# A change to a kernel

A Trainium2 kernel in Tile. Each change is traced through the code before it is run; then its result is given, and at the end why.

## The inputs

From the reference program:

~~~python
D_MODEL = 1024
BATCH = 1
SEQ = 512
DEPTH = 1
GRID_W = 64
CTX_LEN = 256
SSD_HEAD_DIM = 64
SSD_INNER = D_MODEL
SSD_HEADS = SSD_INNER // SSD_HEAD_DIM
SSD_GROUPS = 4
SSD_STATE = 128
SSD_CHUNK = 128
D_CONV = 5
SSD_NORM_EPS = 1e-5
XBC_W = SSD_INNER + 2 * SSD_GROUPS * SSD_STATE
POOL_W = D_MODEL // 2
POOL_WINDOWS = (2, 4, 8, 16)
POOL_GROUPS = len(POOL_WINDOWS)
POOL_GW = POOL_W // POOL_GROUPS
GMLP_W = D_MODEL // 2
GMLP_GROUPS = 4
GMLP_GW = GMLP_W // GMLP_GROUPS
GMLP_CHUNK = 128
LN_EPS = 1e-5
N_BRANCH = 3
MOE_GROUPS = 4
EXPERTS_PER_GROUP = 4
N_EXPERTS = MOE_GROUPS * EXPERTS_PER_GROUP
MOE_TOP_K = 2
D_EXPERT = D_MODEL // 2
RMS_EPS = 1e-6
OFF_Z = 0
OFF_XBC = OFF_Z + SSD_INNER
OFF_DT = OFF_XBC + XBC_W
OFF_POOL = OFF_DT + 2 * SSD_HEADS
OFF_GMLP = OFF_POOL + POOL_W
OFF_GATE = OFF_GMLP + 2 * GMLP_W
PROJ_W = OFF_GATE + N_BRANCH * D_MODEL
kernel_name = 'hybrid_ssd_pool_gmlp_hmoe_dit'
F32 = jnp.float32
~~~

The reference program's inputs, by name, type and shape:

~~~text
x: float32 [1, 512, 1024]
c: float32 [1, 1024]
ctx: float32 [1, 256, 1024]
c_ctx: float32 [1024]
w_mod: float32 [1, 1024, 6144]
b_mod: float32 [1, 6144]
g_norm1: float32 [1, 1024]
g_norm2: float32 [1, 1024]
w_in: float32 [1, 1024, 7712]
conv_w: float32 [1, 5, 2048]
conv_b: float32 [1, 2048]
dt_bias: float32 [1, 2, 16]
a_log: float32 [1, 2, 16]
d_skip: float32 [1, 16]
ssd_norm_g: float32 [1, 1024]
pool_w: float32 [1, 4, 128, 128]
pool_scale: float32 [1, 512]
gmlp_ln_g: float32 [1, 512]
gmlp_ln_b: float32 [1, 512]
gmlp_ws: float32 [1, 4, 128, 128]
gmlp_bs: float32 [1, 4, 128]
w_br_ssd: float32 [1, 1024, 1024]
w_br_pool: float32 [1, 512, 1024]
w_br_gmlp: float32 [1, 512, 1024]
w_o: float32 [1, 1024, 1024]
w_rg: float32 [1, 1024, 4]
b_rg: float32 [1, 4]
w_re: float32 [1, 1024, 16]
b_re: float32 [1, 16]
w_e_in: float32 [1, 16, 1024, 1024]
w_e_out: float32 [1, 16, 512, 1024]
g_final: float32 [1024]
~~~

## The kernel

This version passes the check below. Parts that the changes do not touch are left out, as marked.

~~~python
from contextlib import ExitStack, nullcontext
import concourse.bass as bass
import concourse.tile as tile
from concourse import mybir
from concourse._compat import with_exitstack
FT = mybir.dt.float32
FR = mybir.dt.float32r
BF = mybir.dt.bfloat16
I32 = mybir.dt.int32
AF = mybir.ActivationFunctionType
OP = mybir.AluOpType
PSUM = bass.MemoryType.PSUM
DRAM = bass.MemoryType.DRAM
D = 1024
L = 512
LC = 256
KD = 8
NH = 16
NG = 4
NS = 128
HD = 64
NX = 16
DE = 512
OFF_XBC = 1024
OFF_DT = 3072
OFF_POOL = 3104
OFF_GMLP = 3616
OFF_GATE = 4640
PW = 7712
GW = 64
WINDOWS = (2, 4, 8, 16)
CW = 2 + LC + 2 + L + 2
NOV = 7
def dap(t, off, ap):
    return bass.AP(tensor=t.tensor, offset=t.offset + off, ap=ap)
@with_exitstack
def backbone_kernel(ctx: ExitStack, tc: tile.TileContext, x, c, ctxt, c_ctx, w_mod, b_mod, g_norm1,
# ... lines 38 to 41 left out
    V, S, G, T = nc.vector, nc.scalar, nc.gpsimd, nc.tensor
    def probe(name, t):
        if dbg is not None and name in dbg:
            nc.sync.dma_start(dbg[name], t)
    def pool(name, bufs=1, space=None, side="left"):
        kw = {"space": space} if space else {"reuse_waits": "tile"}
        return tc.tile_pool(name=name, bufs=bufs, **({"side": side} if space is None else {}), **kw)
    cst = ctx.enter_context(pool("cst"))
    drp = ctx.enter_context(pool("drp", space=DRAM))
    eod = drp.tile([2 * L, D], FT)
    rawp = ctx.enter_context(pool("rawp", 4))
    hip = ctx.enter_context(pool("hip", 3))
# ... lines 54 to 56 left out
    tmp = ctx.enter_context(pool("tmp", 3, PSUM))
    small = ctx.enter_context(pool("small", 2))
    def pacc(shape=None):
        return acc.tile(shape or [128, 512], FT, tag="acc", name="pacc")
    def ptmp(shape=None, dt=FT):
        return tmp.tile(shape or [128, 512], dt, tag="tmp", name="ptmp")
    more_hl = []
    nsplit = [0]
    lo_eng = [V]
    def split(raw, n, after=None):
        nsplit[0] += 1
        hp_, lp_ = more_hl if more_hl and nsplit[0] % 4 == 0 else (hip, lop)
        hi = hp_.tile([128, 1024], FR, tag="hi", name="hi")
        lo = lp_.tile([128, 1024], FR, tag="lo", name="lo")
        S.activation(hi[:, :n], raw[:, :n], AF.Copy)
        with tc.issue_after(after.ins) if after else nullcontext():
            lo_eng[0].tensor_tensor(lo[:, :n], raw[:, :n], hi[:, :n].bitcast(FT), op=OP.subtract)
        return hi, lo
    def unit(ap, k, n):
        raw = rawp.tile([128, 1024], FT, tag="raw", name="raw")
        nc.sync.dma_start(raw[:, :k * n].rearrange("p (k n) -> p k n", k=k), ap)
        hi, lo = split(raw, k * n)
        return (hi[:, :k * n].rearrange("p (k n) -> p k n", k=k),
                lo[:, :k * n].rearrange("p (k n) -> p k n", k=k))
    def cols(w, width, k0, k, c0, n):
        return dap(w, k0 * 128 * width + c0, [[width, 128], [128 * width, k], [1, n]])
    def mm3(ps, sh, sl, mh, ml, first, last):
        T.matmul(ps, lhsT=sh, rhs=mh, start=first, stop=False)
        T.matmul(ps, lhsT=sh, rhs=ml, start=False, stop=False)
        T.matmul(ps, lhsT=sl, rhs=mh, start=False, stop=last)
    def rsqrt(outt, ss, n, eps, sl):
        a, y, t = (small.tile([128, 8], FT, tag=f"rs{i}", name=f"rs{i}")[:, sl] for i in range(3))
        V.tensor_scalar(a, ss, 1.0 / n, eps, op0=OP.mult, op1=OP.add)
        S.activation(y, a, AF.Sqrt)
        V.reciprocal(y, y)
        V.tensor_tensor(t, y, y, op=OP.mult)
        V.tensor_tensor(t, t, a, op=OP.mult)
        V.tensor_scalar(t, t, -0.5, 1.5, op0=OP.mult, op1=OP.add)
        V.tensor_tensor(outt, y, t, op=OP.mult)
    def late_rows(stack, rd):
        ap_ = stack.enter_context(pool("lrow"))
        oner = ap_.tile([128, 4], FR)
        V.tensor_copy(oner, ones[:, 0:4])
        def block(b):
            a = ap_.tile([128, D], FT, tag="lacc", name="lacc")
            G.memset(a, 0.0)
            nc.sync.dma_start(a[0:1], dap(b_mod, (2 + b) * D, [[D, 1], [1, D]]))
            for k in range(KD):
                raw = rawp.tile([128, 1024], FT, tag="raw", name="raw")
                nc.sync.dma_start(raw, dap(w_mod, k * 128 * 6144 + (2 + b) * D, [[6144, 128], [1, D]]))
                V.scalar_tensor_tensor(a, raw, sc[:, k:k + 1], a, op0=OP.mult, op1=OP.add)
            hi, lo = split(a, D)
            r = ap_.tile([1, D], FT, name="lr", tag="lr")
            if b == 2:
                gn = ap_.tile([1, D], FT, name="gn2")
                nc.sync.dma_start(gn, dap(g_norm2, 0, [[D, 1], [1, D]]))
            for h in range(2):
                cs = slice(h * 512, (h + 1) * 512)
                pr = ptmp([4, 512])
                T.matmul(pr, lhsT=oner, rhs=hi[:, cs], start=True, stop=False)
                T.matmul(pr, lhsT=oner, rhs=lo[:, cs], start=False, stop=True)
                if b == 2:
                    V.scalar_tensor_tensor(r[:, cs], pr[0:1], 1.0, gn[:, cs], op0=OP.add, op1=OP.mult)
                else:
                    S.activation(r[:, cs], pr[0:1], AF.Copy)
            nc.sync.dma_start(rd[b:b + 1], r)
        return block
    def late_phase(dump):
        mgh, mgl, rowd = dump["mgh"], dump["mgl"], dump["rowd"]
        yp_, hcp = dump["yp_"], dump["hcp"]
        fin = ctx.enter_context(pool("fin"))
        x1 = fin.tile([128, 4, D], FT)
        g2b = fin.tile([128, D], FT)
        more_hl.extend(ctx.enter_context(pool(n)) for n in ("hip2", "lop2"))
        rt = ctx.enter_context(pool("rt"))
        h2d = drp.tile([L, D], FT)
        p6 = ExitStack()
        xp = p6.enter_context(pool("xp2", 2))
        oh = rt.tile([128, 4, 2, 16], FT)
        mb = rt.tile([128, 4, 16], BF)
        rk = rt.tile([128, 4, 16], FT)
        aux = rt.tile([128, 4, 16, 2], FR)
        wsp = rt.tile([128, 4, 16, 2], FR)
        ust = rt.tile([128, 128], BF)
        V.tensor_scalar(ust, jp, 0.0, None, op0=OP.is_gt)
        onb = rt.tile([128, 128], BF)
        V.memset(onb, 1.0)
        thr = rt.tile([128, 4, 4], FT)
# ... lines 145 to 147 left out
        iot = rt.tile([128, 128], FT)
        G.iota(iot, pattern=[[1, 128]], base=-10000, channel_multiplier=0, allow_small_or_imprecise_dtypes=True)
        tb = rt.tile([128, 4, 2], FT)
# ... lines 151 to 154 left out
        off2 = rt.tile([128, 2], FT)
        G.memset(off2[:, 0:1], 1024.0)
        G.memset(off2[:, 1:2], 2048.0)
        V.tensor_copy(aux[:, :, :, 0], tb[:, :, 0:1].to_broadcast([128, 4, 16]))
        g1b = xp.tile([128, D], FT, name="g1b", bufs=1)
        sh2b = xp.tile([128, D], FT, name="sh2b", bufs=1)
        gs2b = xp.tile([128, D], FT, name="gs2b", bufs=1)
        for i, r in enumerate((g1b, sh2b, gs2b, g2b)):
            nc.sync.dma_start(r, dap(rowd, i * D, [[0, 128], [1, D]]))
        mcol = rt.tile([128, 2, KD], FT)
        for i in range(2):
            G.dma_start(mcol[:, i], dap(rowd, (1 + i) * D, [[1, 128], [128, KD]]))
        wrs = rt.tile([128, KD, 20], FT)
# ... lines 168 to 172 left out
        brs = rt.tile([128, 20], FT)
        V.tensor_tensor(brs, pb, brt, op=OP.add)
        s2 = rt.tile([128, 4, 2], FT)
        s3 = rt.tile([128, 4], FT)
        r2 = rt.tile([128, 4], FT)
        lgh = rt.tile([128, 4, 20], FT)
        lg = rt.tile([128, 4, 20], FT)
        h2 = [xp.tile([128, D], FT, name=f"h2{t}", bufs=1) for t in range(4)]
        junk = xp.tile([128, 512], BF, name="junk", bufs=1)
        def evac(t, h, po):
            cs = slice(h * 512, (h + 1) * 512)
            m = h2[t][:, cs]
            V.tensor_tensor(m, po, g1b[:, cs], op=OP.mult)
            V.tensor_tensor(x1[:, t, cs], x1[:, t, cs], m, op=OP.add)
            G.tensor_tensor(m, x1[:, t, cs], gs2b[:, cs], op=OP.mult)
            pt = ptmp([128, 4, 128])
            ht = xp.tile([128, 4, 128], FT, tag="ht", name="ht")
            for k in range(4):
                T.transpose(pt[:, k], x1[:, t, (h * 4 + k) * 128:(h * 4 + k + 1) * 128], ident)
            S.activation(ht, pt, AF.Copy)
            S.activation(junk, x1[:, t, cs], AF.Square, accum_out=s2[:, t, h:h + 1])
            pl = ptmp([128, 20])
            for k in range(4):
                T.matmul(pl, lhsT=ht[:, k], rhs=wrs[:, h * 4 + k], start=k == 0, stop=k == 3)
            if h == 0:
                S.activation(lgh[:, t], pl, AF.Copy)
                return
            V.tensor_tensor(lgh[:, t], lgh[:, t], pl, op=OP.add)
            V.tensor_tensor(s3[:, t:t + 1], s2[:, t, 0:1], s2[:, t, 1:2], op=OP.add)
            r = r2[:, t:t + 1]
            rsqrt(r, s3[:, t:t + 1], D, 1e-6, slice(t, t + 1))
            V.scalar_tensor_tensor(lg[:, t], lgh[:, t], r, brs, op0=OP.mult, op1=OP.add)
            m = h2[t][:, 0:512]
            S.activation(m, m, AF.Copy, scale=r)
            G.tensor_tensor(m, m, sh2b[:, 0:512], op=OP.add)
            m = h2[t][:, 512:D]
            V.scalar_tensor_tensor(m, m, r, sh2b[:, 512:D], op0=OP.mult, op1=OP.add)
            nc.sync.dma_start(h2d[t * 128:(t + 1) * 128], h2[t])
        def wo_unit(u, h):
            return unit(cols(w_o, D, u * 2, 2, h * 512, 512), 2, 512)
        def wo_mm(po, t, u, w):
            ts = slice(t * 128, (t + 1) * 128)
            for kk in range(2):
                k = u * 2 + kk
                mm3(po, mgh[:, k, ts], mgl[:, k, ts], w[0][:, kk], w[1][:, kk], k == 0, k == KD - 1)
        po = [pacc() for _ in range(4)]
        for u in range(4):
            w = wo_unit(u, 0)
            nc.sync.dma_start(x1[:, u], dap(x, u * 128 * D, [[D, 128], [1, D]]))
            for t in range(4):
                wo_mm(po[t], t, u, w)
        ws_ = [wo_unit(u, 1) for u in range(4)]
        for t in range(4):
# ... lines 226 to 236 left out
    def route(lg, oh, mb, rk, aux, wsp, ust, onb, thr, tb):
        AX = mybir.AxisListType.X
        def sm(shape, name):
            return small.tile([128] + shape, FT, tag=name, name=name, bufs=1)
        def b4(v):
            return v.unsqueeze(3).to_broadcast([128, 4, 4, 4])
# ... lines 243 to 247 left out
        V.tensor_reduce(r, c, axis=AX, op=OP.add)
        r5 = r.rearrange("p (t s) j -> p t s j", t=4)
# ... lines 250 to 263 left out
        def weights():
# ... lines 265 to 280 left out
            V.tensor_copy(wsp[:, :, :, 0], vv[:, :, 0])
            V.tensor_tensor(wsp[:, :, :, 1], vv[:, :, 0], wsp[:, :, :, 0].bitcast(FT), op=OP.subtract)
            probe("wt", wt)
        return weights
    def moe(q):
        rt, fin = q["rt"], q["fin"]
        rk, aux, wsp, iot, h2d, off2 = (q[n] for n in ("rk", "aux", "wsp", "iot", "h2d", "off2"))
        x1, g2b = q["x1"], q["g2b"]
        mb, oh, onb = q["mb"], q["oh"], q["onb"]
        raw2 = ctx.enter_context(pool("raw2", 14, side="right"))
        raw3 = ctx.enter_context(pool("raw3", side="right"))
        mp = ctx.enter_context(pool("mp"))
        xg4 = q["yp_"].tile([128, 4, D], FT, tag="y", name="xg4")
        xg = [xg4[:, i] for i in range(2)]
        G.memset(xg4[:, 0:2], 0.0)
        xhl = q["hcp"].tile([128, 4, KD, 128], FR, tag="h", name="xhl")
# ... lines 297 to 299 left out
        ring = [xg4[:, 2], xg4[:, 3]] + [raw3.tile([128, D], FT, name=f"r{i}") for i in range(7)]
        w1rows = w_e_in.rearrange("a e k n -> (a e k) n")
        w2rows = w_e_out.rearrange("a e k n -> (a e k) n")
        nraw = [0]
        chain = [None]
        def munit(e, k, out_w, widx):
            rows = w2rows if out_w else w1rows
            if widx is None:
                n = nraw[0] % 27
                nraw[0] += 1
                if n < 18:
                    p_, tag = (raw2, "raw2") if n < 14 else (rawp, "raw")
                    raw = p_.tile([128, 1024], FT, tag=tag, name=tag)
                else:
                    raw = ring[n - 18]
                r0 = e * (DE if out_w else D) + k * 128
                nc.sync.dma_start(raw, rows[r0:r0 + 128])
            else:
                raw = rawp.tile([128, 1024], FT, tag="raw", name="raw")
                c0 = k + (KD if out_w else 0)
                G.indirect_dma_start(out=raw, out_offset=None, in_=rows,
                                     in_offset=bass.IndirectOffsetOnAxis(ap=widx[:, c0:c0 + 1], axis=0))
            return split(raw, 1024, chain[0] if widx is None and nraw[0] <= 4 else None)
        def x_t(xgt):
            for h in range(2):
                pt = ptmp([128, 4, 128])
                for k in range(4):
                    T.transpose(pt[:, k], xgt[:, (h * 4 + k) * 128:(h * 4 + k + 1) * 128], ident)
                S.activation(xh[:, h * 4:h * 4 + 4], pt, AF.Copy)
                V.tensor_tensor(xl[:, h * 4:h * 4 + 4], pt, xh[:, h * 4:h * 4 + 4].bitcast(FT), op=OP.subtract)
        def e_in(e, widx=None):
            pg = [pacc(), pacc()]
            for k in range(KD):
                wh, wl = munit(e, k, False, widx)
                for h in range(2):
                    cs = slice(h * 512, (h + 1) * 512)
                    mm3(pg[h], xh[:, k], xl[:, k], wh[:, cs], wl[:, cs], k == 0, k == KD - 1)
            hid = mp.tile([128, 512], FT, tag="hid", name="hid")
            S.activation(hid, pg[0], AF.Silu)
            V.tensor_tensor(hid, hid, pg[1], op=OP.mult)
            return hid
        def hid_t(hid):
            pt = ptmp([128, 4, 128])
            for k in range(4):
                T.transpose(pt[:, k], hid[:, k * 128:(k + 1) * 128], ident)
            S.activation(hh, pt, AF.Copy)
            return hh, hl, V.tensor_tensor(hl, pt, hh.bitcast(FT), op=OP.subtract)
        def e_out(e, hhl, widx=None, w=None, halves=None):
            po = [pacc(), pacc()]
            if halves and w is None:
# ... lines 350 to 360 left out
            return po
        def scatter(eo, idx):
            return G.indirect_dma_start(out=eod[:, :], out_offset=bass.IndirectOffsetOnAxis(ap=idx, axis=0),
                                        in_=eo, in_offset=None, bounds_check=2 * L - 1, oob_is_err=False)
        def store(po, wcol, idx):
            eo = mp.tile([128, D], FT, tag="eo", name="eo")
            for h in range(2):
                cs = slice(h * 512, (h + 1) * 512)
                S.activation(eo[:, cs], po[h], AF.Copy, scale=wcol)
                G.tensor_tensor(eo[:, cs], eo[:, cs], g2b[:, cs], op=OP.mult)
            return scatter(eo, idx)
        idx = rt.tile([128, 2, NX], I32, name="idx")
        toki, rowi = idx[:, 0], idx[:, 1]
        wsl = rt.tile([128, NX], FT, name="wsl")
        def slots(e0, e1, w=None):
            px = ptmp([128, 2, 2, 2])
            for e in range(e0, e1):
                if e not in sels:
                    sels[e] = sel2[e % 2]
                    sel_i[e] = V.tensor_tensor(sels[e], iot[:, None, :].to_broadcast([128, 4, 128]),
                                    rk[:, :, e:e + 1].to_broadcast([128, 4, 128]), op=OP.is_equal)
                for n, what in enumerate((aux, wsp)):
                    if w is None or w == n:
                        for t in range(4):
                            T.matmul(px[:, n, e - e0], lhsT=sels[e][:, t], rhs=what[:, t, e], start=t == 0,
                                     stop=t == 3)
            es = slice(e0, e1)
            if w != 1:
                chain[0] = V.tensor_tensor(idx[:, :, es].rearrange("p a e -> p e a"), px[:, 0, :e1 - e0],
                                off2[:, None, :].to_broadcast([128, e1 - e0, 2]), op=OP.add)
            if w != 0:
                V.tensor_reduce(wsl[:, es], px[:, 1, :e1 - e0], axis=mybir.AxisListType.X, op=OP.add)
        sels, sel_i = {}, {}
        def gather(dst, idx):
            G.indirect_dma_start(out=dst, out_offset=None, in_=h2d[:, :],
                                 in_offset=bass.IndirectOffsetOnAxis(ap=idx, axis=0),
                                 bounds_check=L - 1, oob_is_err=False)
        for e in range(2):
            slots(e, e + 1, 0)
            gather(xg[e], toki[:, e:e + 1])
        with tc.issue_after(sel_i[1].ins):
            q["weights"]()
        for t in ring[2:]:
            V.tensor_copy(t[:, 0:1], xg[1][:, 0:1])
        x_t(xg[0])
        own = {}
        def own_rows(e):
            q_ = mp.tile([128, L], FT, tag="eg", name="tokens")
            tokf = rt.tile([128, 1], FT, name=f"tokf{e}")
            G.iota(q_, pattern=[[1, L]], base=0, channel_multiplier=0, allow_small_or_imprecise_dtypes=True)
            V.tensor_copy(tokf, toki[:, e:e + 1])
            sel = raw2.tile([128, L], FR, tag="raw2", name="own")
            V.tensor_scalar(sel, q_, tokf, None, op0=OP.is_equal)
            eh = raw2.tile([128, D], FR, tag="raw2", name="eh")
            el = raw2.tile([128, D], FR, tag="raw2", name="el")
            def half(h, po):
                cs = slice(h * 512, (h + 1) * 512)
                eg = mp.tile([128, 512], FT, tag="eg", name="eg")
                V.scalar_tensor_tensor(eg, po, wsl[:, e:e + 1], g2b[:, cs], op0=OP.mult, op1=OP.mult)
                S.activation(eh[:, cs], eg, AF.Copy)
                V.tensor_tensor(el[:, cs], eg, eh[:, cs].bitcast(FT), op=OP.subtract)
            def add(pt, t, cs, first):
                ts = slice(t * 128, (t + 1) * 128)
                T.matmul(pt, lhsT=sel[:, ts], rhs=eh[:, cs], start=first, stop=False)
                T.matmul(pt, lhsT=sel[:, ts], rhs=el[:, cs], start=False, stop=not first)
# ... lines 426 to 429 left out
        cnt, nov, inc, bas = (rt.tile([128, NX], FT, name=f"ov{i}") for i in range(4))
        V.tensor_copy(cnt, pc_)
        V.tensor_scalar(nov, cnt, 128.0, None, op0=OP.is_gt)
# ... lines 433 to 438 left out
        V.tensor_tensor(bas, inc, nov, op=OP.subtract)
        tot = rt.tile([1, 1], I32, name="tot")
        V.tensor_copy(tot, inc[0:1, 15:16])
        scat = []
        last = NX - 1
        hid = [None] * NX
        def out_step(e):
            sc_ = store(e_out(e, hid[e]), wsl[:, e:e + 1], rowi[:, e:e + 1])
            for o in scat:
                tc.declare_no_dep(sc_.ins, o.ins, reason="rows of other slots")
            scat.append(sc_)
        for e in range(last + 1):
            hid[e] = e_in(e)
            if e == 0:
                slots(0, 2, 1)
                slots(2, 4)
            if 1 < e + 2 < NX:
                gather(xg[e % 2], toki[:, e + 2:e + 3])
            if 2 * e + 4 < NX:
                slots(2 * e + 4, 2 * e + 6)
            if e < last:
                x_t(xg[(e + 1) % 2])
            if 0 < e < last:
                out_step(e - 1)
            hid[e] = hid_t(hid[e])
            if e == last - 1:
                own[e] = own_rows(e)
                e_out(e, hid[e], halves=own[e][1])
        sf = rt.tile([128, 4, 2], FT, name="sf")
        sv = rt.tile([128, 4], FT, name="sv")
        rf = rt.tile([128, 4], FT, name="rf")
        pre = rt.tile([128, 1], FT, name="pre")
        def add_rows(engs, after={}):
            for t in range(4):
                ev = [raw2.tile([128, D], FT, tag="raw2", name="ev") for _ in range(2)]
                for j in range(2):
                    nc.sync.dma_start(ev[j], dap(eod, (t * 256 + j) * D, [[2 * D, 128], [1, D]]))
                for j in range(2):
                    with tc.issue_after(after[engs[t]].ins) if engs[t] in after else nullcontext():
                        engs[t].tensor_tensor(x1[:, t], x1[:, t], ev[j], op=OP.add)
        def finish(t0, t1):
            rsqrt(rf[:, t0:t1], sv[:, t0:t1], D, 1e-6, slice(t0, t1))
            for t in range(t0, t1):
                o = raw2.tile([128, D], FT, tag="raw2", name="o")
                V.scalar_tensor_tensor(o, x1[:, t], rf[:, t:t + 1], gfb, op0=OP.mult, op1=OP.mult)
                nc.sync.dma_start(out[0, t * 128:(t + 1) * 128], o)
# ... lines 485 to 487 left out
        gfb = raw2.tile([128, D], FT, tag="raw2", name="gfb")
        nc.sync.dma_start(gfb, dap(g_final, 0, [[0, 128], [1, D]]))
        e_out(last, hid[last], w=w, halves=own[last][1])
        tc.keep_in_program_order(S.activation(pre, onb[:, 0:1], AF.Sqrt))
        for t in range(4):
            for h in range(2):
# ... lines 494 to 498 left out
                q_ = mp.tile([128, 512], FT, tag="hid", name="sq")
# ... lines 500 to 503 left out
        with tc.If(more > 0):
            zt = raw2.tile([128, D], FT, tag="raw2", name="zt")
# ... lines 506 to 508 left out
            it = rt.tile([128, 1], FT, name="it")
            V.memset(it, 0.0)
            i16 = rt.tile([128, NX], FT, name="i16")
            G.iota(i16, pattern=[[1, NX]], base=0, channel_multiplier=0, allow_small_or_imprecise_dtypes=True)
            wof = rt.tile([128, 12], FT, name="wof")
# ... lines 514 to 517 left out
            with tc.For_i(0, more, 1):
                ox = rt.tile([128, NX], FT, name="ox")
                oy = rt.tile([128, NX], FT, name="oy")
                o1 = rt.tile([128, 4], FT, name="o1")
# ... lines 522 to 527 left out
                rc = rt.tile([128, 4], FT, name="rc")
                au = rt.tile([128, 4, 4], FR, name="au")
                jj = rt.tile([128, 4, 16], FT, name="jj")
# ... lines 531 to 536 left out
                js = rt.tile([128, 4], FT, name="js")
# ... lines 538 to 546 left out
                ow = rt.tile([128, 1], FT, name="ow")
                ti = rt.tile([128, 2], I32, name="oti")
                V.tensor_tensor(ti, px[:, 0:2], off2, op=OP.add)
                V.tensor_reduce(ow, px[:, 2:4], axis=mybir.AxisListType.X, op=OP.add)
                wf = rt.tile([128, 12], FT, name="wf")
                wi = rt.tile([128, 12], I32, name="wi")
# ... lines 553 to 560 left out
            for t in range(4):
                q_ = raw2.tile([128, D], FT, tag="raw2", name="sq")
                S.activation(q_, x1[:, t], AF.Square, accum_out=sv[:, t:t + 1])
            finish(0, 4)
    jp = cst.tile([128, 128], I32)
    G.iota(jp, pattern=[[1, 128]], base=0, channel_multiplier=-1)
    ident = cst.tile([128, 128], FT)
    V.tensor_scalar(ident, jp, 0.0, None, op0=OP.is_equal)
    mge = cst.tile([128, 128], FT)
    V.tensor_scalar(mge, jp, 0.0, None, op0=OP.is_ge)
    mle = cst.tile([128, 128], FT)
    V.tensor_scalar(mle, jp, 0.0, None, op0=OP.is_le)
    ones = cst.tile([128, 128], FT)
    V.memset(ones, 1.0)
    prow = rawp.tile([128, 1024], FT, tag="raw", name="prow")[:, :128]
# ... lines 576 to 584 left out
    crow = rawp.tile([128, 1024], FT, tag="raw", name="crow")[:80, :128]
# ... lines 586 to 589 left out
    pcol = cst.tile([128, 208], FT)
    V.tensor_copy(pcol[:, :76], pp0[:, :76])
    V.tensor_copy(pcol[:, 128:208], pp0[:, 128:208])
    sc = cst.tile([128, 16], FT)
    S.activation(sc, pcol[:, 0:16], AF.Silu)
    bsc1 = cst.tile([128, 8], FT)
    V.tensor_scalar(bsc1, pcol[:, 32:40], 1.0, None, op0=OP.add)
    dtb = cst.tile([128, 32], FT)
    G.dma_start(dtb, dap(dt_bias, 0, [[0, 128], [1, 32]]))
    aneg = cst.tile([128, 32], FT)
    G.dma_start(aneg, dap(a_log, 0, [[0, 128], [1, 32]]))
    dsk = cst.tile([128, 16], FT)
    G.dma_start(dsk, dap(d_skip, 0, [[0, 128], [1, 16]]))
    brt = cst.tile([128, 20], FT)
    G.dma_start(brt[:, 0:4], dap(b_rg, 0, [[0, 128], [1, 4]]))
    G.dma_start(brt[:, 4:20], dap(b_re, 0, [[0, 128], [1, 16]]))
    wrt = cst.tile([128, KD, 20], FT)
# ... lines 607 to 609 left out
    hcp = ctx.enter_context(pool("hcp"))
    hC = hcp.tile([128, 2, KD, LC], FR, tag="h", name="hC")
    hCh, hCl = hC[:, 0], hC[:, 1]
    htp = ph.enter_context(pool("htp"))
    hTh = htp.tile([128, KD, L], FR)
    hTl = htp.tile([128, KD, L], FR)
    gs = cst.tile([128, KD, 2], FT)
    sh = cst.tile([128, KD, 2], FT)
    cs4 = cst.tile([128, KD, 4], FR)
# ... lines 619 to 621 left out
    sel4 = cst.tile([4, 2], FT)
    V.tensor_tensor(sel4, ident[0:4, 0:2], ident[0:4, 2:4], op=OP.add)
    with ExitStack() as p1:
        xp = p1.enter_context(pool("xp"))
        f1p = p1.enter_context(pool("f1p", 2))
        xt = {}
        ss = cst.tile([128, 6], FT)
        rstd = cst.tile([128, 6], FT)
        def load_x(t):
            xi = xp.tile([128, D], FT, name=f"x{t}")
            src, off = (ctxt, t) if t < 2 else (x, t - 2)
            nc.sync.dma_start(xi, dap(src, off * 128 * D, [[D, 128], [1, D]]))
            xt[t] = xi
            sq = f1p.tile([128, D], FT, tag="sq", name="sq", bufs=1)
            S.activation(sq, xi, AF.Square, accum_out=ss[:, t:t + 1])
        def norm_x(t0, t1):
            rsqrt(rstd[:, t0:t1], ss[:, t0:t1], D, 1e-6, slice(t0, t1))
            for t in range(t0, t1):
                V.tensor_scalar(xt[t], xt[t], rstd[:, t:t + 1], None, op0=OP.mult)
        for hf in range(2):
            pm = [ptmp([4, 512]) for _ in range(2)]
            for k in range(KD):
                raw = rawp.tile([128, 1024], FT, tag="raw", name="raw")
# ... lines 645 to 659 left out
            mrow = f1p.tile([4, 2, 512], FT, tag="mrow", name="mrow")
# ... lines 661 to 667 left out
            def bc(c0):
                return pcol[:, c0 + hf * 4:c0 + hf * 4 + 4].unsqueeze(2).to_broadcast([128, 4, 2])
# ... lines 670 to 672 left out
            for j in range(hf * 4, hf * 4 + 4):
                for dst_h, dst_l, ts, q in ((hTh, hTl, range(2, 6), 0), (hCh, hCl, range(2), 1)):
# ... lines 675 to 678 left out
                    f = f1p.tile([128, 512], FT, tag="f", name="f")
# ... lines 680 to 682 left out
                    V.tensor_tensor(dst_l[:, j, :], f[:, :n], dst_h[:, j, :].bitcast(FT), op=OP.subtract)
    yp_ = ctx.enter_context(pool("yp", side="right"))
    ytok = yp_.tile([128, 4, D], FT, tag="y", name="ytok")
    sq_ = ExitStack()
    ssd = sq_.enter_context(pool("ssd", side="right"))
    dtt = ssd.tile([128, 6, 32], FT)
    ag = ssd.tile([128, 6, 32], FT)
    cdec = ssd.tile([128, 6, 32], FT)
    dtde = ssd.tile([128, 6, 32], FT)
    nag = ssd.tile([128, 6, 32], FT)
    expa = ssd.tile([128, 6, 32], FT)
    agd = drp.tile([4, 4, 2, 4, 128], FT)
    zero = ssd.tile([128, 128], FT)
# ... lines 696 to 698 left out
    def dt_phase():
        with ExitStack() as p:
# ... lines 701 to 707 left out
            dr = dp.tile([32, 768], FT, name="dr")
# ... lines 709 to 713 left out
            w = [dp.tile([128, 6, 32], FT, name=f"dw{i}") for i in range(6)]
# ... lines 715 to 729 left out
            ea = dp.tile([128, 32], FT, name="ea")
# ... lines 731 to 748 left out
            ar = dp.tile([32, 4, 128], FT, name="ar")
# ... lines 750 to 755 left out
    xr = [cvp.tile([128, CW], FT, name=f"xr{i}") for i in range(2)]
# ... lines 757 to 759 left out
    cvw = sq_.enter_context(pool("cvw", 2, side="right"))
    xrn = [0]
    def conv_tile(ct, px, pcx):
# ... lines 763 to 770 left out
        o = cvw.tile([128, CW - 4], FT, tag="cv", name="cv")
        oo = o[:, lo0:]
        def wcol(j):
            return pcol[:, 128 + j * 16 + ct:129 + j * 16 + ct]
# ... lines 775 to 777 left out
        if isC:
            CT[ct - 12] = xtp.tile([128, L], FT, tag="CT", name="CT")
            S.activation(CT[ct - 12], oo, AF.Silu)
            return
        if ct >= 8:
            BT[ct - 8] = xtp.tile([128, L], FT, tag="BT", name="BT")
            btok[ct - 8] = xtp.tile([128, 6, 128], FT, tag="btok", name="btok")
# ... lines 785 to 788 left out
        else:
            S.activation(o, o, AF.Silu)
            xs = o[:, LC + 2:]
            if ct % 2 == 0:
                xtok[ct // 2] = xtp.tile([128, 6, 256], FT, tag="xtok", name="xtok")
# ... lines 794 to 802 left out
    def xbc_tile(ct):
        px = pacc()
        pcx = None
        wh, wl = unit(cols(w_in, PW, 0, KD, OFF_XBC + ct * 128, 128), KD, 128)
        for k in range(KD):
            mm3(px, wh[:, k], wl[:, k], hTh[:, k, :], hTl[:, k, :], k == 0, k == KD - 1)
        if ct < 12:
            if pc2[1] % 2 == 0:
                pc2[0] = cxp.tile([128, 2, LC], FT, tag="cx", name="pc2")
            pcx = pc2[0][:, pc2[1] % 2]
            pc2[1] += 1
            for k in range(KD):
                mm3(pcx, wh[:, k], wl[:, k], hCh[:, k, :], hCl[:, k, :], k == 0, k == KD - 1)
        conv_tile(ct, px, pcx)
# ... lines 817 to 819 left out
    wsT = mixp.tile([128, 4, 128], FT)
    mixb = mixp.tile([128, 4, 128], FT)
    pwt = mixp.tile([128, 4, 128], FT)
    inv = mixp.tile([128, 4, 72], FT)
    def mix_prep():
        mx = rawp.tile([128, 1024], FT, tag="raw", name="mx")
# ... lines 826 to 834 left out
        T.matmul(pr, lhsT=ones, rhs=wsT, start=True, stop=True)
# ... lines 836 to 852 left out
    ep = sq_.enter_context(pool("ep", 2, side="right"))
    epw = sq_.enter_context(pool("epw", 4, side="right"))
    def ssd_group(g):
        xt_ = xtok[g]
        x4 = xt_.rearrange("p t (k d) -> p t k d", k=4)
        def hb(t, a, b, d, n=64):
            return t[:, a:b, d * 16 + g * 4:d * 16 + g * 4 + 4].unsqueeze(3).to_broadcast([128, b - a, 4, n])
        xe = [hp.tile([128, 5, 4, 64], FT, tag=f"xe{d}", name=f"xe{d}") for d in range(2)]
# ... lines 861 to 863 left out
        xd = hp.tile([128, 4, 4, 64], FT, tag="xd", name="xd")
        for k in range(4):
            S.activation(xd[:, :, k], x4[:, 2:6, k], AF.Copy, scale=dsk[:, g * 4 + k:g * 4 + k + 1])
        hin = [hp.tile([128, 4, 4, 64], FT, tag=f"h{d}", name=f"h{d}") for d in range(2)]
        hc = [hp.tile([128, 4, 64], FT, tag=f"hc{d}", name=f"hc{d}") for d in range(2)]
# ... lines 869 to 884 left out
        for cc in range(4):
# ... lines 886 to 889 left out
            w = wts[g, cc]
            cs = CT[g][:, cc * 128:(cc + 1) * 128]
            for d in range(2):
                T.matmul(pfb[:, d], lhsT=cs, rhs=hin[d][:, cc], start=True, stop=True)
            for k in range(4):
                T.matmul(pd[:, k], lhsT=w[:, k, :], rhs=x4[:, 2 + cc, k], start=True, stop=True)
            yv = ytok[:, cc, g * 256:(g + 1) * 256].rearrange("p (k d) -> p k d", k=4)
            t1 = ep.tile([128, 2, 4, 64], FT, tag="y1", name="y1")
            ea = expa[:, 2 + cc].rearrange("p (d h) -> p d h", d=2)[:, :, g * 4:g * 4 + 4]
            V.tensor_tensor(t1, pfb, ea.unsqueeze(3).to_broadcast([128, 2, 4, 64]), op=OP.mult)
            V.tensor_tensor(t1[:, 0], t1[:, 0], t1[:, 1], op=OP.add)
# ... lines 901 to 904 left out
    def ssd_decay(g):
        for cc in range(4):
            t = 2 + cc
            agb = ep.tile([128, 2, 4, 128], FT, tag="agb", name="agb")
# ... lines 909 to 913 left out
            cbl = ep.tile([128, 128], FT, tag="cbl", name="cbl")
            cbu = ep.tile([128, 128], FT, tag="cbu", name="cbu")
            V.tensor_tensor(cbl, pcb, mge, op=OP.mult)
            V.tensor_tensor(cbu, pcb, mle, op=OP.mult)
            w = epw.tile([128, 4, 128], FT, tag="w", name="w")
# ... lines 919 to 931 left out
    def tm_block(w, width, c0):
        pv = [pacc() for _ in range(4)]
        for u in range(4):
            wh, wl = unit(cols(w, width, u * 2, 2, c0, 512), 2, 512)
            for kk in range(2):
                k = u * 2 + kk
                for t in range(4):
                    a, b = hTh[:, k, t * 128:(t + 1) * 128], hTl[:, k, t * 128:(t + 1) * 128]
                    T.matmul(pv[t], lhsT=a, rhs=wh[:, kk], start=k == 0, stop=False)
                    T.matmul(pv[t], lhsT=a, rhs=wl[:, kk], start=False, stop=False)
                    T.matmul(pv[t], lhsT=b, rhs=wh[:, kk], start=False, stop=k == KD - 1)
        return pv
    def cm_block(w, width, c0, sh_, sl_, kn=KD):
        px = [pacc(), pacc()]
        for u in range(kn // 4):
            wh, wl = unit(cols(w, width, u * 4, 4, c0, 256), 4, 256)
            for i in range(2):
                for kk in range(4):
                    k = u * 4 + kk
                    mm3(px[i], wh[:, kk, i * 128:(i + 1) * 128], wl[:, kk, i * 128:(i + 1) * 128],
                        sh_[:, k, :], sl_[:, k, :], k == 0, k == kn - 1)
        return px
    def split_to(dh, dl, f):
        S.activation(dh, f, AF.Copy)
        V.tensor_tensor(dl, f, dh.bitcast(FT), op=OP.subtract)
    def z_block(b):
        pz = tm_block(w_in, PW, b * 512)
        for t in range(4):
            S.activation(ytok[:, t, b * 512:(b + 1) * 512], pz[t], AF.Silu)
    def bc(g):
        xbc_tile(8 + g)
        xbc_tile(12 + g)
    def xx(g):
        xbc_tile(2 * g)
        xbc_tile(2 * g + 1)
# ... lines 967 to 982 left out
    ygh = brp.tile([128, 4, L], FR)
    ygl = brp.tile([128, 4, L], FR)
    yph = brp.tile([128, 4, L], FR)
    ypl = brp.tile([128, 4, L], FR)
    with ExitStack() as p3:
        gp = p3.enter_context(pool("gp"))
        hx = hcp.tile([128, 4096], FT, tag="h", name="hx")
# ... lines 990 to 992 left out
        def v_block():
            pv = tm_block(w_in, PW, OFF_GMLP + 512)
            for t in range(4):
                v = vt[:, t]
                S.activation(v, pv[t], AF.Gelu_apprx_tanh)
                bn = small.tile([128, 6], FT, tag="bn", name="bn")
                mv = small.tile([128, 2], FT, tag="mv", name="mv")
                rv = small.tile([128, 1], FT, tag="rv", name="rv")
                V.bn_stats(bn, v)
                V.bn_aggr(mv, bn)
                rsqrt(rv, mv[:, 1:2], 1.0, 1e-5, slice(0, 1))
                V.tensor_scalar(v, v, mv[:, 0:1], rv, op0=OP.subtract, op1=OP.mult)
        def u_block(b):
            pu = cm_block(w_in, PW, OFF_GMLP + b * 256, hTh, hTl)
            for i in range(2):
                g = b * 2 + i
                u = gp.tile([128, 512], FT, tag="u", name="u", bufs=2)
# ... lines 1010 to 1020 left out
        def pool_block(b, engs):
            pp = cm_block(w_in, PW, OFF_POOL + b * 256, hTh, hTl)
            for i in (1, 0):
                gi = b * 2 + i
                E = engs[i]
# ... lines 1026 to 1033 left out
                bufs = [gp.tile([128, 8, 80], FT, tag=f"b{j}", name=f"b{j}") for j in range(2)]
# ... lines 1035 to 1040 left out
                rp = gp.tile([128, 24, 64], FT, tag="rp", name="rp")
# ... lines 1042 to 1047 left out
                rb = [gp.tile([128, 24, 64], FT, tag="r0", name="r0"), rp]
# ... lines 1049 to 1054 left out
                o = gp.tile([128, 512], FT, tag=f"o", name=f"o", bufs=2)
# ... lines 1056 to 1060 left out
        def pool_out(b):
            for gi in (b * 2, b * 2 + 1):
                py = ptmp()
                T.matmul(py, lhsT=pwt[:, gi], rhs=po_[gi], start=True, stop=True)
                S.activation(yph[:, gi], py, AF.Copy, scale=pcol[:, 64 + gi:65 + gi])
                V.scalar_tensor_tensor(ypl[:, gi], py, pcol[:, 64 + gi:65 + gi], yph[:, gi].bitcast(FT),
                                       op0=OP.mult, op1=OP.subtract)
# ... lines 1068 to 1075 left out
    ysh = brp.tile([128, KD, L], FR)
    ysl = brp.tile([128, KD, L], FR)
    with ExitStack() as p4:
        zp = p4.enter_context(pool("zp"))
        sy = cst.tile([128, 4], FT)
        ry = cst.tile([128, 4], FT)
        for t in range(4):
            q = zp.tile([128, D], FT, tag="sqy", name="sqy")
            S.activation(q, ytok[:, t], AF.Square, accum_out=sy[:, t:t + 1])
        rsqrt(ry, sy, D, 1e-5, slice(0, 4))
        for t in range(4):
            V.tensor_scalar(ytok[:, t], ytok[:, t], ry[:, t:t + 1], None, op0=OP.mult)
        for k in range(KD):
            py = ptmp()
            for t in range(4):
                T.transpose(py[:, t * 128:(t + 1) * 128], ytok[:, t, k * 128:(k + 1) * 128], ident)
            gc = pcol[:, 56 + k:57 + k]
            S.activation(ysh[:, k], py, AF.Copy, scale=gc)
            V.scalar_tensor_tensor(ysl[:, k], py, gc, ysh[:, k].bitcast(FT), op0=OP.mult, op1=OP.subtract)
    mgl = hcp.tile([128, KD, L], FR, tag="h", name="mgl")
    mgh = yp_.tile([128, KD, L], FR, tag="y", name="mgh")
    rowd = drp.tile([4, D], FT)
    with ExitStack() as p5:
        lrow = late_rows(p5, rowd)
        sgp = p5.enter_context(pool("sgp", 2))
        for b in range(4):
            m = [sgp.tile([128, 512], FT, tag=f"mg{i}", name=f"mg{i}", bufs=1) for i in range(2)]
            for j, (gi, wb, kn, bh, bl) in enumerate(((1, w_br_pool, 4, yph, ypl), (2, w_br_gmlp, 4, ygh, ygl),
# ... lines 1104 to 1106 left out
                for i in range(2):
                    q = sgp.tile([128, 512], FT, tag=f"sg{i}", name=f"sg{i}")
# ... lines 1109 to 1111 left out
                for i in range(2):
                    if j == 0:
                        V.tensor_tensor(m[i], sg[i], pb[i], op=OP.mult)
                    else:
                        V.tensor_tensor(sg[i], sg[i], pb[i], op=OP.mult)
                        V.tensor_tensor(m[i], m[i], sg[i], op=OP.add)
                    if j == 2:
                        split_to(mgh[:, b * 2 + i], mgl[:, b * 2 + i], m[i])
# ... lines 1120 to 1124 left out
_INS = ['x', 'c', 'ctx', 'c_ctx', 'w_mod', 'b_mod', 'g_norm1', 'g_norm2', 'w_in', 'conv_w', 'conv_b',
# ... lines 1126 to 1128 left out
def kernel(**inputs):
# ... lines 1130 to 1134 left out
    for name in _INS:
        a = _np.ascontiguousarray(inputs[name])
        arrays[f"in_{name}_dram"] = a
        args.append(nc.dram_tensor(f"in_{name}_dram", a.shape, mybir.dt.from_np(a.dtype),
                                   kind="ExternalInput").ap())
    args.append(nc.dram_tensor("out_0_dram", (1, L, D), FT, kind="ExternalOutput").ap())
# ... lines 1141 to 1145 left out
~~~

## The check

Each version is built for the chip and then run in the instruction-level simulator with its race detector on. The run must end, and the outputs must be finite and agree with the reference within bounds. A version can fail by a data race, a semaphore race, a deadlock, NaN or inf, wrong values, a read of memory that it has not written, or a refusal by the build. The simulator fills memory that was never written with NaN and refuses most reads of bytes that still belong to an earlier tile. Tile gives a tile its slot at its first write; tiles of one tag take their slots in the order in which the code first writes them, while other ready work may be reordered; a deadlock over slots is found when the kernel is built.

## Change 1, to the kernel above

~~~diff
--- before.py
+++ after.py
@@ -130,13 +130,14 @@
         more_hl.extend(ctx.enter_context(pool(n)) for n in ("hip2", "lop2"))
         rt = ctx.enter_context(pool("rt"))
         h2d = drp.tile([L, D], FT)
+        raw3 = ctx.enter_context(pool("raw3"))
         p6 = ExitStack()
         xp = p6.enter_context(pool("xp2", 2))
         oh = rt.tile([128, 4, 2, 16], FT)
         mb = rt.tile([128, 4, 16], BF)
         rk = rt.tile([128, 4, 16], FT)
-        aux = rt.tile([128, 4, 16, 2], FR)
-        wsp = rt.tile([128, 4, 16, 2], FR)
+        aw = rt.tile([128, 4, 16, 4], FR)
+        aux, wsp = aw[:, :, :, 0:2], aw[:, :, :, 2:4]
         ust = rt.tile([128, 128], BF)
         V.tensor_scalar(ust, jp, 0.0, None, op0=OP.is_gt)
         onb = rt.tile([128, 128], BF)
@@ -156,9 +157,9 @@
         G.memset(off2[:, 0:1], 1024.0)
         G.memset(off2[:, 1:2], 2048.0)
         V.tensor_copy(aux[:, :, :, 0], tb[:, :, 0:1].to_broadcast([128, 4, 16]))
-        g1b = xp.tile([128, D], FT, name="g1b", bufs=1)
-        sh2b = xp.tile([128, D], FT, name="sh2b", bufs=1)
-        gs2b = xp.tile([128, D], FT, name="gs2b", bufs=1)
+        g1b = raw3.tile([128, D], FT, tag="r4", name="g1b")
+        sh2b = raw3.tile([128, D], FT, tag="r5", name="sh2b")
+        gs2b = raw3.tile([128, D], FT, tag="r6", name="gs2b")
         for i, r in enumerate((g1b, sh2b, gs2b, g2b)):
             nc.sync.dma_start(r, dap(rowd, i * D, [[0, 128], [1, D]]))
         mcol = rt.tile([128, 2, KD], FT)
@@ -177,7 +178,7 @@
         r2 = rt.tile([128, 4], FT)
         lgh = rt.tile([128, 4, 20], FT)
         lg = rt.tile([128, 4, 20], FT)
-        h2 = [xp.tile([128, D], FT, name=f"h2{t}", bufs=1) for t in range(4)]
+        h2 = [raw3.tile([128, D], FT, tag=f"r{t}", name=f"h2{t}") for t in range(4)]
         junk = xp.tile([128, 512], BF, name="junk", bufs=1)
         def evac(t, h, po):
             cs = slice(h * 512, (h + 1) * 512)
@@ -214,7 +215,7 @@
             ts = slice(t * 128, (t + 1) * 128)
             for kk in range(2):
                 k = u * 2 + kk
-                mm3(po, mgh[:, k, ts], mgl[:, k, ts], w[0][:, kk], w[1][:, kk], k == 0, k == KD - 1)
+                mm3(po, mgh[t // 2][:, k, t % 2 * 128:t % 2 * 128 + 128], mgl[:, k, ts], w[0][:, kk], w[1][:, kk], k == 0, k == KD - 1)
         po = [pacc() for _ in range(4)]
         for u in range(4):
             w = wo_unit(u, 0)
@@ -284,20 +285,24 @@
         return weights
     def moe(q):
         rt, fin = q["rt"], q["fin"]
-        rk, aux, wsp, iot, h2d, off2 = (q[n] for n in ("rk", "aux", "wsp", "iot", "h2d", "off2"))
+        rk, aw, aux, wsp, iot, h2d, off2 = (q[n] for n in ("rk", "aw", "aux", "wsp", "iot", "h2d", "off2"))
         x1, g2b = q["x1"], q["g2b"]
         mb, oh, onb = q["mb"], q["oh"], q["onb"]
         raw2 = ctx.enter_context(pool("raw2", 14, side="right"))
-        raw3 = ctx.enter_context(pool("raw3", side="right"))
+        raw3, (hip2, lop2) = q["raw3"], more_hl
+        more_hl.clear()
         mp = ctx.enter_context(pool("mp"))
-        xg4 = q["yp_"].tile([128, 4, D], FT, tag="y", name="xg4")
-        xg = [xg4[:, i] for i in range(2)]
-        G.memset(xg4[:, 0:2], 0.0)
+        xg2 = q["yp_"].tile([128, 2, D], FT, tag="y1", name="xg2")
+        xg = [xg2[:, i] for i in range(2)]
+        G.memset(xg2, 0.0)
         xhl = q["hcp"].tile([128, 4, KD, 128], FR, tag="h", name="xhl")
         xh, xl = xhl[:, 0], xhl[:, 1]
         hh, hl = xhl[:, 2, 0:4], xhl[:, 2, 4:8]
         sel2 = [xhl[:, 3, 0:4], xhl[:, 3, 4:8]]
-        ring = [xg4[:, 2], xg4[:, 3]] + [raw3.tile([128, D], FT, name=f"r{i}") for i in range(7)]
+        rr = [raw3.tile([128, D], FT, tag=f"r{i}", name=f"r{i}") for i in range(7)]
+        ry_ = q["yp_"].tile([128, 2, D], FT, tag="y0", name="ry")
+        ring = [rr[0], rr[1], ry_[:, 0], ry_[:, 1], hip2.tile([128, D], FT, tag="hi", name="rh"),
+                lop2.tile([128, D], FT, tag="lo", name="rl"), rr[4], rr[2], rr[5], rr[6], rr[3]]
         w1rows = w_e_in.rearrange("a e k n -> (a e k) n")
         w2rows = w_e_out.rearrange("a e k n -> (a e k) n")
         nraw = [0]
@@ -305,7 +310,7 @@
         def munit(e, k, out_w, widx):
             rows = w2rows if out_w else w1rows
             if widx is None:
-                n = nraw[0] % 27
+                n = nraw[0] % 29
                 nraw[0] += 1
                 if n < 18:
                     p_, tag = (raw2, "raw2") if n < 14 else (rawp, "raw")
@@ -327,13 +332,15 @@
                     T.transpose(pt[:, k], xgt[:, (h * 4 + k) * 128:(h * 4 + k + 1) * 128], ident)
                 S.activation(xh[:, h * 4:h * 4 + 4], pt, AF.Copy)
                 V.tensor_tensor(xl[:, h * 4:h * 4 + 4], pt, xh[:, h * 4:h * 4 + 4].bitcast(FT), op=OP.subtract)
-        def e_in(e, widx=None):
+        def e_in(e, widx=None, amid=None):
             pg = [pacc(), pacc()]
             for k in range(KD):
                 wh, wl = munit(e, k, False, widx)
                 for h in range(2):
                     cs = slice(h * 512, (h + 1) * 512)
                     mm3(pg[h], xh[:, k], xl[:, k], wh[:, cs], wl[:, cs], k == 0, k == KD - 1)
+                if amid and k == (6 if e == 0 else 3):
+                    amid(e)
             hid = mp.tile([128, 512], FT, tag="hid", name="hid")
             S.activation(hid, pg[0], AF.Silu)
             V.tensor_tensor(hid, hid, pg[1], op=OP.mult)
@@ -373,23 +380,21 @@
         toki, rowi = idx[:, 0], idx[:, 1]
         wsl = rt.tile([128, NX], FT, name="wsl")
         def slots(e0, e1, w=None):
-            px = ptmp([128, 2, 2, 2])
+            px = ptmp([128, 2, 4])
+            cs = slice(0, 4) if w is None else slice(w * 2, w * 2 + 2)
             for e in range(e0, e1):
                 if e not in sels:
                     sels[e] = sel2[e % 2]
                     sel_i[e] = V.tensor_tensor(sels[e], iot[:, None, :].to_broadcast([128, 4, 128]),
                                     rk[:, :, e:e + 1].to_broadcast([128, 4, 128]), op=OP.is_equal)
-                for n, what in enumerate((aux, wsp)):
-                    if w is None or w == n:
-                        for t in range(4):
-                            T.matmul(px[:, n, e - e0], lhsT=sels[e][:, t], rhs=what[:, t, e], start=t == 0,
-                                     stop=t == 3)
+                for t in range(4):
+                    T.matmul(px[:, e - e0, cs], lhsT=sels[e][:, t], rhs=aw[:, t, e, cs], start=t == 0, stop=t == 3)
             es = slice(e0, e1)
             if w != 1:
-                chain[0] = V.tensor_tensor(idx[:, :, es].rearrange("p a e -> p e a"), px[:, 0, :e1 - e0],
+                chain[0] = V.tensor_tensor(idx[:, :, es].rearrange("p a e -> p e a"), px[:, :e1 - e0, 0:2],
                                 off2[:, None, :].to_broadcast([128, e1 - e0, 2]), op=OP.add)
             if w != 0:
-                V.tensor_reduce(wsl[:, es], px[:, 1, :e1 - e0], axis=mybir.AxisListType.X, op=OP.add)
+                V.tensor_reduce(wsl[:, es], px[:, :e1 - e0, 2:4], axis=mybir.AxisListType.X, op=OP.add)
         sels, sel_i = {}, {}
         def gather(dst, idx):
             G.indirect_dma_start(out=dst, out_offset=None, in_=h2d[:, :],
@@ -400,7 +405,7 @@
             gather(xg[e], toki[:, e:e + 1])
         with tc.issue_after(sel_i[1].ins):
             q["weights"]()
-        for t in ring[2:]:
+        for t in ring[8:]:
             V.tensor_copy(t[:, 0:1], xg[1][:, 0:1])
         x_t(xg[0])
         own = {}
@@ -447,15 +452,16 @@
             for o in scat:
                 tc.declare_no_dep(sc_.ins, o.ins, reason="rows of other slots")
             scat.append(sc_)
-        for e in range(last + 1):
-            hid[e] = e_in(e)
+        def between(e):
             if e == 0:
                 slots(0, 2, 1)
                 slots(2, 4)
-            if 1 < e + 2 < NX:
+            elif 2 * e + 2 < NX:
+                slots(2 * e + 2, 2 * e + 4)
+            if e + 2 < NX:
                 gather(xg[e % 2], toki[:, e + 2:e + 3])
-            if 2 * e + 4 < NX:
-                slots(2 * e + 4, 2 * e + 6)
+        for e in range(last + 1):
+            hid[e] = e_in(e, amid=between)
             if e < last:
                 x_t(xg[(e + 1) % 2])
             if 0 < e < last:
@@ -682,7 +688,7 @@
                     S.activation(dst_h[:, j, :], f[:, :n], AF.Copy)
                     V.tensor_tensor(dst_l[:, j, :], f[:, :n], dst_h[:, j, :].bitcast(FT), op=OP.subtract)
     yp_ = ctx.enter_context(pool("yp", side="right"))
-    ytok = yp_.tile([128, 4, D], FT, tag="y", name="ytok")
+    ytok = [yp_.tile([128, 2, D], FT, tag=f"y{i}", name="ytok")[:, j] for i in range(2) for j in range(2)]
     sq_ = ExitStack()
     ssd = sq_.enter_context(pool("ssd", side="right"))
     dtt = ssd.tile([128, 6, 32], FT)
@@ -893,7 +899,7 @@
                 T.matmul(pfb[:, d], lhsT=cs, rhs=hin[d][:, cc], start=True, stop=True)
             for k in range(4):
                 T.matmul(pd[:, k], lhsT=w[:, k, :], rhs=x4[:, 2 + cc, k], start=True, stop=True)
-            yv = ytok[:, cc, g * 256:(g + 1) * 256].rearrange("p (k d) -> p k d", k=4)
+            yv = ytok[cc][:, g * 256:(g + 1) * 256].rearrange("p (k d) -> p k d", k=4)
             t1 = ep.tile([128, 2, 4, 64], FT, tag="y1", name="y1")
             ea = expa[:, 2 + cc].rearrange("p (d h) -> p d h", d=2)[:, :, g * 4:g * 4 + 4]
             V.tensor_tensor(t1, pfb, ea.unsqueeze(3).to_broadcast([128, 2, 4, 64]), op=OP.mult)
@@ -957,7 +963,7 @@
     def z_block(b):
         pz = tm_block(w_in, PW, b * 512)
         for t in range(4):
-            S.activation(ytok[:, t, b * 512:(b + 1) * 512], pz[t], AF.Silu)
+            S.activation(ytok[t][:, b * 512:(b + 1) * 512], pz[t], AF.Silu)
     def bc(g):
         xbc_tile(8 + g)
         xbc_tile(12 + g)
@@ -1081,19 +1087,19 @@
         ry = cst.tile([128, 4], FT)
         for t in range(4):
             q = zp.tile([128, D], FT, tag="sqy", name="sqy")
-            S.activation(q, ytok[:, t], AF.Square, accum_out=sy[:, t:t + 1])
+            S.activation(q, ytok[t], AF.Square, accum_out=sy[:, t:t + 1])
         rsqrt(ry, sy, D, 1e-5, slice(0, 4))
         for t in range(4):
-            V.tensor_scalar(ytok[:, t], ytok[:, t], ry[:, t:t + 1], None, op0=OP.mult)
+            V.tensor_scalar(ytok[t], ytok[t], ry[:, t:t + 1], None, op0=OP.mult)
         for k in range(KD):
             py = ptmp()
             for t in range(4):
-                T.transpose(py[:, t * 128:(t + 1) * 128], ytok[:, t, k * 128:(k + 1) * 128], ident)
+                T.transpose(py[:, t * 128:(t + 1) * 128], ytok[t][:, k * 128:(k + 1) * 128], ident)
             gc = pcol[:, 56 + k:57 + k]
             S.activation(ysh[:, k], py, AF.Copy, scale=gc)
             V.scalar_tensor_tensor(ysl[:, k], py, gc, ysh[:, k].bitcast(FT), op0=OP.mult, op1=OP.subtract)
     mgl = hcp.tile([128, KD, L], FR, tag="h", name="mgl")
-    mgh = yp_.tile([128, KD, L], FR, tag="y", name="mgh")
+    mgh = [yp_.tile([128, KD, 256], FR, tag=f"y{i}", name="mgh") for i in range(2)]
     rowd = drp.tile([4, D], FT)
     with ExitStack() as p5:
         lrow = late_rows(p5, rowd)
@@ -1116,7 +1122,9 @@
                         V.tensor_tensor(sg[i], sg[i], pb[i], op=OP.mult)
                         V.tensor_tensor(m[i], m[i], sg[i], op=OP.add)
                     if j == 2:
-                        split_to(mgh[:, b * 2 + i], mgl[:, b * 2 + i], m[i])
+                        for n in range(2):
+                            ns = slice(n * 256, n * 256 + 256)
+                            split_to(mgh[n][:, b * 2 + i], mgl[:, b * 2 + i, ns], m[i][:, ns])
             lrow(b)
     bp.close()
     ph.close()
~~~

### Trace

1. Hunks, in order.
- late_phase: pool `raw3` now opens on the left before `xp2`. `aux`/`wsp` become column views of `aw` [128,4,16,4]. `g1b, sh2b, gs2b` take tags r4–r6 and `h2[t]` tags r0–r3.
- `wo_mm`: the stationary operand comes from a list of two `mgh` halves.
- moe: `raw3` and the `hip2`/`lop2` pools are taken over and `more_hl` is cleared. `xg2` is on tag y1 and `ry` on y0. The ring has 11 entries and the modulus is 29.
- `e_in` gets `amid`. `slots` uses `px` [128,2,4] and one matmul per t. Pre-touch covers `ring[8:]`. `between(e)` holds the slot and gather work.
- `ytok` becomes a list of four views made in a comprehension. Its users index `ytok[t]`.
- `mgh` becomes two tiles on tags y0 and y1. `split_to` runs twice per block with 256 columns.

2. Space. `raw3` is 7 × 4096 = 28672 bytes per partition. Seven 4096-byte tiles leave `xp2`, whose rest is `ht` 2 × 2048 plus `junk` 1024. While `xp2` is open the sum is unchanged apart from placement. In moe `raw3` merely changes side. `aw` is 64 × 4 × 4 = 1024 bytes against 512 + 512. `yp` is 2 × 8192 against 16384. No growth.

3. `slots`. For `slots(0,1,0)`, `cs` is 0:2 and the output is `px[:, 0, 0:2]`, read by V as `px[:, :1, 0:2]`, shape [128,1,2], matching `idx` rearranged to p e a. For `slots(0,2,1)`, `cs` is 2:4, reduced from `px[:, :2, 2:4]`. Does the second e's start=True harm the first? The Trainium skill's page on PSUM says that `first_mm` clears bits over the bank and not data. The group for e0 has had all four matmuls by then, so its sums stand. Both wsp columns are written in `weights()` before `slots(0,2,1)`. The writer of `aux[..., 1]` lies in lines of route that are left out.

4. `between`. At e=0: slots(0,2,1), slots(2,4), gather of token set 2 into `xg[0]`. At e=1: slots(4,6), gather 3 into `xg[1]`. At e=6: slots(14,16). At e=7: 2e+2 = 16, none. At e=13: gather 15. At e=14 and 15: none. Is `xg[e%2]` still needed in the middle of `e_in(e)`? Its transposes ran in iteration e-1 (`x_t(xg[(e+1) % 2])`), or before the loop for e=0. Its contents have been consumed. Every `toki` column is computed before the gather that reads it.

5. Selectors. `sels[0]` and `sels[1]` live in sel2[0] and sel2[1] until `slots(0,2,1)` has read them, and only then does `slots(2,4)` rewrite both. The call sits after k=6 of e=0, between matmuls into `pg` banks. `px` is in the `tmp` pool, hence another bank, and the open `pg` groups keep their bits.

6. Ring. n = 18..28 maps to ring[0..10], eleven entries: rr0, rr1, ry0, ry1, rh, rl, rr4, rr2, rr5, rr6, rr3. 18 + 11 = 29 agrees. `hip2` tag hi and `lop2` tag lo have 4096-byte slots, and after `more_hl.clear()` no `split` asks them for another tile. The unpacking of two pools precedes the clear. rr3 is touched from `xg[1]`, which is gathered from h2d after `h2[3]` is stored, so that wait is met.

7. `mgh` halves. t=3 reads `mgh[1][:, k, 128:256]`, and the split with n=1 writes tokens 256..511 there. These agree. Both list elements have different tags.

8. `ytok`. The line is `[yp_.tile([128, 2, D], FT, tag=f"y{i}", name="ytok")[:, j] for i in range(2) for j in range(2)]`. How many tiles does it make? The element expression, the `tile()` call included, is evaluated for each (i, j): (0,0), (0,1), (1,0), (1,1). That gives four tiles: A and B on y0, C and E on y1. `ytok[0]` is A[:,0] and `ytok[1]` is B[:,1]. They are not two rows of one tile.

9. Can A and B be live together? `yp_` comes from `pool("yp", side="right")` with `bufs=1`, so y0 has one slot of 8192 bytes. That the touched rows are different bytes does not help, because a slot goes to a tile as a whole. B gets it at its first write, once A is released, and A is released only after all of A's accessors.

10. First trips. `z_block(0)` has `S.activation(ytok[t][:, b*512:...], pz[t], AF.Silu)`. If it is the first writer, t=0 gives A the slot and t=1 needs it for B. A's accessors still to come include `z_block(1)`, `ssd_group`, and in p4 the Square, the `tensor_scalar` and the transposes. The order of z_block and ssd_group calls is left out, yet all of them precede p4.

11. Does A's release depend on B? `V.tensor_scalar(ytok[t], ytok[t], ry[:, t:t+1], ...)` for t=0 reads `ry`, made by `rsqrt(ry, sy, D, 1e-5, slice(0, 4))` from all four columns of `sy`. Column 1 is the accumulator output of `S.activation(q, ytok[1], AF.Square, ...)`, which reads B. So B's first write waits for A's release, that waits for A's scaling, that for `ry`, that for the Square of B, and that for B's first write. The cycle is closed.

12. Could reordering open it? No. Every link is a data dependency or the slot itself. If B were written first, A would wait on B by the same `ry` link. C and E on y1 form the same cycle. `pz` adds pressure, since the `pz[1]` bank is not freed, but the cycle does not need it.

13. Weighing. Slots, gathers, ring and `mgh` hold up on the printed lines. The left-out uses of `aux` and `wsp` stay open and come later. The `ytok` comprehension asks one slot for two simultaneously live tiles, twice, on every schedule. The forecast is a slot deadlock, found while the kernel is built, before any value is computed.

Verdict before the run: it deadlocks (chance of passing: 4 in 100).

### Result

The version deadlocked.

~~~text
DeadlockException: Deadlock detected!
Tile hx_2942 (needed by I-3005, InstMemset from kernel.py::1035) is waiting for a slot of tag 'h' of pool 'hcp' (bufs=1); all of that tag's slots are held by hC_129.
Tile ytok_528 (needed by I-1201, InstActivation from kernel.py::966) is waiting for a slot of tag 'y0' of pool 'yp' (bufs=1); all of that tag's slots are held by ytok_527.
Tile ytok_530 (needed by I-1203, InstActivation from kernel.py::966) is waiting for a slot of tag 'y1' of pool 'yp' (bufs=1); all of that tag's slots are held by ytok_529.
Tile agb_2152 (needed by I-2153, InstDMACopy from kernel.py::915) is waiting for a slot of tag 'agb' (without tag= or offset=, a tile's tag is its name) of pool 'ep' (bufs=2); all of that tag's slots are held by agb_2098, agb_2125.
Tile y1_1784 (needed by I-1785, InstTensorTensor from kernel.py::905) is waiting for a slot of tag 'y1' (without tag= or offset=, a tile's tag is its name) of pool 'ep' (bufs=2); all of that tag's slots are held by y1_1314, y1_1341.
Tile ptmp_1804 (needed by I-1805, InstMatmult from kernel.py::899) is waiting for a slot of tag 'tmp' of pool 'tmp' (bufs=3); all of that tag's slots are held by ptmp_1776, ptmp_1777, ptmp_1790.
Tile w_2133 (needed by I-2134, InstActivation from kernel.py::928) is waiting for a slot of tag 'w' (without tag= or offset=, a tile's tag is its name) of pool 'epw' (bufs=4); all of that tag's slots are held by w_1649, w_1676, w_1703, w_2106.
Tile hi_2302 (needed by I-2304, InstActivation from kernel.py::71) is waiting for a slot of tag 'hi' (without tag= or offset=, a tile's tag is its name) of pool 'hip' (bufs=3); all of that tag's slots are held by hi_2212, hi_2242, hi_2272.
Tile cv_2081 (needed by I-2082, InstActivation from kernel.py::781) is waiting for a slot of tag 'cv' (without tag= or offset=, a tile's tag is its name) of pool 'cvw' (bufs=2); all of that tag's slots are held by cv_1888, cv_2005.
[cut]
~~~

## Trying a fix

Steps 8 to 11 found this fault: the comprehension calls `tile()` four times. The message shows `ytok_528` waiting on y0 for `ytok_527` and `ytok_530` on y1 for `ytok_529`, all needed by line 966 before either holder can be released.

~~~diff
--- before.py
+++ after.py
@@ -689,5 +689,6 @@
                     V.tensor_tensor(dst_l[:, j, :], f[:, :n], dst_h[:, j, :].bitcast(FT), op=OP.subtract)
     yp_ = ctx.enter_context(pool("yp", side="right"))
-    ytok = [yp_.tile([128, 2, D], FT, tag=f"y{i}", name="ytok")[:, j] for i in range(2) for j in range(2)]
+    yt2 = [yp_.tile([128, 2, D], FT, tag=f"y{i}", name="ytok") for i in range(2)]
+    ytok = [y[:, j] for y in yt2 for j in range(2)]
     sq_ = ExitStack()
     ssd = sq_.enter_context(pool("ssd", side="right"))
~~~

Two tiles now fill the two one-slot tags y0 and y1, and all four rows are views of them, so no `ytok` write waits for the slot of another `ytok` tile. Space stays at 2 × 8192 bytes. The two halves of `mgh` follow once their `ytok` tile is released, then `ry` and `xg2`. The risk lies in the later slot handovers of `raw3`, `hip2` and `lop2`, and in values that the first deadlock kept from being checked; the printed lines show no fault there. Chance of passing: 85 in 100.

The patched version passed the check.

The run confirms that two tiles on the tags `y0` and `y1`, each with two row views, build and give values within bounds; no slot deadlock lay behind the first. It was not run on a chip. The patch cures the fault for the check and gives up nothing of the change. The same run covers the later handovers of `raw3`, `hip2` and `lop2`, though none was tested alone.

## Why change 1 failed

A tag has as many slots as its pool's `bufs` where its `tile()` calls give no `bufs=` of their own, and a slot goes to a whole tile, whichever rows are used. The rule comes from the check's statement on slots and the message's wording. Before the change one `ytok` tile on tag `y` held all four rows, so the first write to any row claimed the slot for all of them.

On a chip. The build stops while the instructions are being ordered, so no program exists and nothing reaches a chip.

The trace in hindsight. The forecast of a deadlock was right. Step 8 decided it by counting the `tile()` calls, and steps 9 and 11 hold as well. Step 10 left open who writes first, because the call order is left out; the message names the `z_block` activation as the write that waits. Step 3 left the writer of `aux[..., 1]` open. The patched version has that code and the same `slots`, `between`, ring of 11 and `mgh` halves, so these doubts end for this check. The trace named no second fault, and the run showed none.

To carry over. When one tile is split into several views built in a comprehension, count how often `tile()` is evaluated, and compare the tiles that are live together under each tag with that tag's `bufs` (the pool's, unless `tile()` gives its own).
